# A change to a kernel

A Trainium2 kernel in Tile for eight cores. Each change is traced through the code before it is run; then its result is given, and at the end why.

## The reference

~~~python
import jax, jax.numpy as jnp
from jax import lax
import numpy as np
D_MODEL = 1024
BATCH = 1
SEQ = 1024
DEPTH = 1
FOURIER_GROUPS = 4
FOURIER_GROUP_DIM = 128
D_FOURIER = FOURIER_GROUPS * FOURIER_GROUP_DIM
D_CONV = D_MODEL
CONV_WIDTH = 3
N_BRANCHES = 2
D_IN_PROJ = D_FOURIER + 3 * D_CONV + N_BRANCHES * D_MODEL
N_EXPERTS = 16
EC_CAPACITY = 2
D_EXPERT = 2048
N_MOD = 6
RMS_EPS = 1e-6
kernel_name = "hybrid_fourier_shortconv_ecmoe_block"
def rms_norm(x, g):
    xf = x.astype(jnp.float32)
    y = xf * lax.rsqrt(jnp.mean(xf * xf, axis=-1, keepdims=True) + RMS_EPS)
    return (y * g.astype(jnp.float32)).astype(x.dtype)
def modulate(h, shift, scale):
    return h * (1 + scale[:, None, :]) + shift[:, None, :]
def fourier_mix(u):
    b, s, _ = u.shape
    ug = u.reshape(b, s, FOURIER_GROUPS, FOURIER_GROUP_DIM).astype(jnp.float32)
    f = jnp.fft.fftn(ug, axes=(1, 3), norm="ortho")
    return jnp.real(f).reshape(b, s, D_FOURIER).astype(u.dtype)
def centred_conv3(u, w):
    s = u.shape[1]
    up = jnp.pad(u, ((0, 0), (1, 1), (0, 0)))
    return up[:, 0:s] * w[0] + up[:, 1:s + 1] * w[1] + up[:, 2:s + 2] * w[2]
def expert_choice_moe(h, w_router, b_router, w_gate_e, w_up_e, w_down_e):
    b, s, d = h.shape
    cap = EC_CAPACITY * s // N_EXPERTS
    logits = jnp.einsum('bsd,de->bse', h, w_router).astype(jnp.float32) + b_router.astype(jnp.float32)
    probs = jax.nn.softmax(logits, axis=-1)
    vals, idx = lax.top_k(jnp.swapaxes(probs, 1, 2), cap)
    xe = jax.vmap(lambda hb, ib: hb[ib])(h, idx)
    a = jnp.einsum('becd,edf->becf', xe, w_gate_e)
    u = jnp.einsum('becd,edf->becf', xe, w_up_e)
    y = jnp.einsum('becf,efd->becd', jax.nn.silu(a) * u, w_down_e)
    y = y * vals[..., None].astype(y.dtype)
    return jax.vmap(lambda yb, ib: jnp.zeros((s, d), yb.dtype).at[ib.reshape(-1)].add(yb.reshape(-1, d)))(y, idx)
def setup_float32(seed: int = 0) -> dict:
    key = jax.random.key(0)
    ks = jax.random.split(key, 20)
    f32 = jnp.float32
    nrm = lambda k, shape, scale: (jax.random.normal(k, shape, f32) * scale).astype(f32)
    D = D_MODEL
    return {
        "x": nrm(ks[0], (BATCH, SEQ, D), 1.0),
        "c": nrm(ks[1], (BATCH, D), 1.0),
        "w_ada": nrm(ks[2], (DEPTH, D, N_MOD * D), 0.5 * D ** -0.5),
        "b_ada": nrm(ks[3], (DEPTH, N_MOD * D), 0.02),
        "g_norm_mix": 1.0 + nrm(ks[4], (DEPTH, D), 0.02),
        "w_in": nrm(ks[5], (DEPTH, D, D_IN_PROJ), D ** -0.5),
        "b_gate": nrm(ks[6], (DEPTH, N_BRANCHES * D), 0.02),
        "w_fourier": nrm(ks[7], (DEPTH, D_FOURIER, D), D_FOURIER ** -0.5),
        "w_conv": nrm(ks[8], (DEPTH, CONV_WIDTH, D_CONV), CONV_WIDTH ** -0.5),
        "w_conv_out": nrm(ks[9], (DEPTH, D_CONV, D), D_CONV ** -0.5),
        "w_o": nrm(ks[10], (DEPTH, D, D), D ** -0.5),
        "g_norm_moe": 1.0 + nrm(ks[11], (DEPTH, D), 0.02),
        "w_router": nrm(ks[12], (DEPTH, D, N_EXPERTS), D ** -0.5),
        "b_router": nrm(ks[13], (DEPTH, N_EXPERTS), 0.01),
        "w_gate_e": nrm(ks[14], (DEPTH, N_EXPERTS, D, D_EXPERT), D ** -0.5),
        "w_up_e": nrm(ks[15], (DEPTH, N_EXPERTS, D, D_EXPERT), D ** -0.5),
        "w_down_e": nrm(ks[16], (DEPTH, N_EXPERTS, D_EXPERT, D), D_EXPERT ** -0.5),
        "g_final": 1.0 + nrm(ks[17], (D,), 0.02),
    }
def reference_float32(x, c, w_ada, b_ada, g_norm_mix, w_in, b_gate, w_fourier, w_conv, w_conv_out, w_o,
              g_norm_moe, w_router, b_router, w_gate_e, w_up_e, w_down_e, g_final):
    D = D_MODEL
    c_act = jax.nn.silu(c)
    for l in range(DEPTH):
        mod = jnp.einsum('bd,dm->bm', c_act, w_ada[l]) + b_ada[l]
        shift_m, scale_m, gate_m, shift_f, scale_f, gate_f = jnp.split(mod, N_MOD, axis=-1)
        h = modulate(rms_norm(x, g_norm_mix[l]), shift_m, scale_m)
        p = jnp.einsum('bsd,dk->bsk', h, w_in[l])
        o1 = D_FOURIER
        o2 = o1 + D_CONV
        o3 = o2 + D_CONV
        o4 = o3 + D_CONV
        u_f = p[..., :o1]
        v, b_g, c_g = p[..., o1:o2], p[..., o2:o3], p[..., o3:o4]
        g_logits = p[..., o4:] + b_gate[l]
        gate_a = jax.nn.sigmoid(g_logits[..., :D])
        gate_b = jax.nn.sigmoid(g_logits[..., D:])
        y_a = jnp.einsum('bsk,kd->bsd', fourier_mix(u_f), w_fourier[l])
        y_b = jnp.einsum('bsk,kd->bsd', b_g * centred_conv3(c_g * v, w_conv[l]), w_conv_out[l])
        z = gate_a * y_a + gate_b * y_b
        mix_out = jnp.einsum('bsd,de->bse', z, w_o[l])
        x = x + gate_m[:, None, :] * mix_out
        h2 = modulate(rms_norm(x, g_norm_moe[l]), shift_f, scale_f)
        moe_out = expert_choice_moe(h2, w_router[l], b_router[l], w_gate_e[l], w_up_e[l], w_down_e[l])
        x = x + gate_f[:, None, :] * moe_out
    return rms_norm(x, g_final)
_drawn_inputs = setup_float32
def setup_float32(seed=0):
    import zlib
    import numpy as np
    out = dict(_drawn_inputs(seed))
    spreads = {}
    factors = {'b_ada': 2.846,
     'g_norm_mix': 7.05,
     'b_gate': 8.0,
     'g_norm_moe': 53.294,
     'b_router': 64.0,
     'g_final': 8.56,
     'w_fourier': 3.914}
    for name, (base, spread) in spreads.items():
        noise = np.random.default_rng([zlib.crc32(name.encode()), seed]).standard_normal(out[name].shape)
        drawn = base * np.exp(spread * noise) if base else spread * noise
        out[name] = __import__('jax').numpy.asarray(drawn.astype(out[name].dtype))
    for name, factor in factors.items():
        out[name] = (out[name] * factor).astype(out[name].dtype)
    return out
def setup_inputs():
    return {k: jnp.asarray(v).astype(jnp.bfloat16) for k, v in setup_float32(0).items()}
def reference(**inputs):
    out = reference_float32(**{k: v.astype(jnp.float32) for k, v in inputs.items()})
    return jax.tree.map(lambda v: v.astype(jnp.bfloat16), out)
~~~

## The kernel

This version passes the check below. Parts that the changes do not touch are left out, as marked.

~~~python
import contextlib
import numpy as np
# ... lines 3 to 8 stand in the diff
I32 = mybir.dt.int32
ALU = mybir.AluOpType
ACT = mybir.ActivationFunctionType
AX = mybir.AxisListType
# ... lines 13 to 27 stand in the diff
    return {
        "w_ada": (None, None, CORES),
# ... lines 30 to 34 left out
def _tables():
# ... lines 36 to 38 left out
    dft = np.zeros((2, 128, 2, 4, 512), np.float64)
# ... lines 40 to 55 left out
    for r, st in enumerate((2.0**23, 2.0**16, 2.0**9)):
# ... lines 57 to 76 left out
def _body(tc, ins, outs):
    nc = tc.nc
    pe, dve, act, pool_e, sp = nc.tensor, nc.vector, nc.scalar, nc.gpsimd, nc.sync
# ... lines 80 to 86 left out
    pid = nc.partition_id()
    x = ins["x"][0]
    sync_dep = mybir.DependencyInfo(mybir.DependencyClass.Sync, mybir.DependencyReason.DATA)
    def after(inst, gate):
# ... lines 91 to 96 stand in the diff
        def R(name, shape, dt):
            kb = OFF[name] if name in OFF else OFF[name.rstrip("0123456789")]
# ... lines 99 to 110 stand in the diff
            n_mark[0] += 1
            return pool_e.memset(marks[:, n_mark[0] - 1:n_mark[0]], 0.0)
        cst = K("cst", [128, 8, 128], BF)
        cf = K("cf", [128, 18], F32)
        sel = K("sel", [48, 2, 128], BF)
        oh = K("oh", [8, 8, 128], BF)
        ident, cosd, sind, triu, iota, ones, id_16th, id_x16 = (cst[:, i, :] for i in range(8))
        sgn = cf[:, 16:17]
# ... lines 119 to 130 stand in the diff
        small = K("small", [128, 16], F32)
        one1 = K("one1", [1, 8], BF)
# ... lines 133 to 142 stand in the diff
        win = R("win", [128, 8, 768], BF)
        dft = R("dft", [128, 2, 4, 512], BF)
        xm = R("xm", [128, 1024], BF)
        g2 = R("g2", [128, 1024], BF)
        wa = ins["w_ada"][0].rearrange("(p k) n -> p k n", p=128)
        wi = ins["w_in"][0].rearrange("(k p) n -> p k n", p=128)
# ... lines 149 to 153 left out
        sp.dma_start(out=xm[:], in_=x[bass.ds(pid * 128, 128), :])
# ... lines 155 to 162 left out
        pool_e.dma_start(out=cf[:], in_=d_f[bass.ds(pid, 1), :, :].rearrange("o p c -> p (o c)"))
        pool_e.dma_start(out=grow[:], in_=ins["g_norm_mix"][0, :].rearrange("(k p) -> k p", k=8))
# ... lines 165 to 171 left out
        chunks = {}
        loads = []
        def load_chunk(gate=None):
            j = len(loads)
            e, kind, i = order[j]
            if place[j] == "W":
                w = wpool.tile([128, 4096], BF, name=f"w{kind}{e}{i}", tag="w", bufs=NW)
            else:
                w = rpool.tile([128, 4096], BF, name=f"w{kind}{e}{i}", offset=place[j] * 1024)
            if kind == "d":
                d = sp.dma_start(
                    out=w[:].rearrange("p (k n) -> p k n", k=4),
                    in_=ins["w_down_e"][0, e, i * 512:(i + 1) * 512, :].rearrange("(k p) n -> p k n", p=128))
            else:
                src = ins["w_gate_e" if kind == "g" else "w_up_e"][0, e]
                d = sp.dma_start(
                    out=w[:].rearrange("p (k n) -> p k n", k=8),
                    in_=src[:, i * 512:(i + 1) * 512].rearrange("(k p) n -> p k n", p=128))
            if gate is not None:
                after(d, gate)
            if j >= 2:
                after(d, loads[j - 2])
            loads.append(d)
            chunks[e, kind, i] = w
# ... lines 196 to 202 stand in the diff
        ss = K("ss", [128, 4], F32)
        junk = R("junk", [128, 1024], BF)
        xh = R("xh", [128, 1024], F16)
        xT = R("xT", [128, 8, 128], F16)
        act.activation(sc[:], ccol[:], ACT.Sigmoid)
        dve.tensor_tensor(cT[:], sc[:], ccol[:], ALU.mult)
        act.activation(junk[:, 0:576], xm[:, 0:576], ACT.Square, accum_out=ss[:, 0:1])
        dve.scalar_tensor_tensor(junk[:, 576:1024], xm[:, 576:1024], 1.0, xm[:, 576:1024], ALU.mult, ALU.mult, accum_out=ss[:, 1:2])
        dve.tensor_copy(id16[:], ident)
        dve.tensor_tensor(ss[:, 2:3], ss[:, 0:1], ss[:, 1:2], ALU.add)
# ... lines 213 to 231 stand in the diff
        act.copy(row[:, 384:768], pr[1][0:1, 0:384])
        inc = cc.remote_dma_broadcast_einops(rows8[:], row[:], remote_sem=cc.sems[0], repeat="R p f -> S (R p) f")
        cc.wait_inc(cc.sems[0], inc, acquire=[rows8[:]])
        inc = cc.remote_dma_broadcast_einops(hB[:], xT[:, 4:8, :].rearrange("p k t -> p (k t)"), remote_sem=cc.sems[2], repeat="R p f -> S p R f")
        cc.wait_inc(cc.sems[2], inc, acquire=[hB[:]])
# ... lines 237 to 251 stand in the diff
            sp.dma_start(out=wo[:, 4 * i:4 * i + 4, :], in_=ins["w_o"][0, 512 * i:512 * (i + 1), :].rearrange("(k p) n -> p k n", p=128))
        sp.dma_start(out=wr[:], in_=ins["w_router"][0].rearrange("(k p) e -> p k e", p=128))
        sp.dma_start(out=br[:], in_=ins["b_router"][0:1, :])
        wfo = R("wfo", [128, 4, 1024], BF)
        wco = R("wco", [128, 8, 1024], BF)
        sp.dma_start(out=wfo[:], in_=ins["w_fourier"][0].rearrange("(k p) n -> p k n", p=128))
        for i in range(2):
            sp.dma_start(out=wco[:, 4 * i:4 * i + 4, :], in_=ins["w_conv_out"][0, 512 * i:512 * (i + 1), :].rearrange("(k p) n -> p k n", p=128))
        sp.dma_start(out=g2[:], in_=ins["g_norm_moe"][0, :].partition_broadcast(128))
        sp.dma_start(out=sel[:], in_=d_sel[bass.ds(pid, 1)].rearrange("o k e c -> k (o e) c"))
        sp.dma_start(out=gfin[:], in_=ins["g_final"][:].partition_broadcast(128))
# ... lines 263 to 266 left out
        th = thi[:].rearrange("p o e -> p (o e)")
        thf = thi[:].bitcast(F32)
# ... lines 269 to 277 stand in the diff
        pm = ps_sm("pm")
        for j in range(6):
            pe.matmul(pm[:, j * 8:(j + 1) * 8], rows8[:, j * 128:(j + 1) * 128], cf[0:8, 8:16], start=True, stop=True)
        modc = K("modc", [128, 8, 6], F32)
# ... lines 282 to 317 stand in the diff
                dve.tensor_scalar(tcv[:], cv[:, 0:1024], wcol[:, 0:1], None, ALU.mult)
            else:
                dve.scalar_tensor_tensor(tcv[:], cv[:, i:1024 + i], wcol[:, i:i + 1], tcv[:], ALU.mult, ALU.add)
        uu = R("uu", [128, 4, 128], BF)
        uh = R("uh", [128, 4, 128], F32)
        for idx, t in enumerate((4, 0, 5, 1, 6, 2, 7, 3)):
            pu = ps_sm(f"pu{t}")
            for k in range(8):
                pe.matmul(pu[:, 0:128], hv(k, t, t + 1).rearrange("p t c -> p (t c)"), win[:, k, 256:384], start=(k == 0), stop=(k == 7))
            if t >= 4:
                act.activation(uh[:, t - 4, :], pu[:, 0:128], ACT.Copy, scale=sgn)
            else:
                dve.tensor_tensor(uu[:, t, :], pu[:, 0:128], uh[:, t, :], ALU.add)
# ... lines 331 to 352 stand in the diff
        cc.wait_inc(cc.sems[3], inc, acquire=[rf[:]])
        r16 = R("r16", [8, 768], F16)
        dve.tensor_copy(r16[:], rows8[:])
        def seg_bcast(seg, emit):
            pos = seg * 1024
            end = pos + 1024
            while pos < end:
                rk = pos // 768
                n = min(end - pos, (rk + 1) * 768 - pos, 512)
                ps = ps_sm(f"sb{pos}")
                o = pos - rk * 768
                pe.matmul(ps[:, 0:n], oh[:, rk, :], r16[:, o:o + n], start=True, stop=True)
                c0 = pos - seg * 1024
                emit(slice(c0, c0 + n), ps[:, 0:n])
                pos += n
        gm = R("gm", [128, 1024], F16)
# ... lines 369 to 445 stand in the diff
        act.copy(x1T[:, 4:8, :], ptx[1][:, 4:8, :])
        dve.tensor_tensor(small[:, 2:3], small[:, 0:1], small[:, 1:2], ALU.add)
        dve.tensor_scalar(small[:, 2:3], small[:, 2:3], 0.25, 1e-6, ALU.mult, ALU.add)
        pool_e.tensor_tensor(small[:, 3:4], small[:, 2:3], mhalf[:], ALU.pow)
        pl = ps_sm("pl")
        for k in range(8):
            pe.matmul(pl[:, 0:16], x1T[:, k, :], a2w[:, k, :], start=(k == 0), stop=(k == 7))
        dve.tensor_scalar(small[:, 4:5], small[:, 3:4], 16.0, None, ALU.mult)
        r16s = small[:, 4:5]
        lg = K("lg", [128, 16], F32)
        dve.scalar_tensor_tensor(lg[:], pl[:, 0:16], r16s, rb[:], ALU.mult, ALU.add)
        nmx = small[:, 5:6]
# ... lines 458 to 466 stand in the diff
        dve.tensor_scalar(exi, exi, -4, 2, ALU.bitwise_and, ALU.bitwise_or)
        pcs = K("pcs", [128, 48], BF)
        pr1 = K("pr1", [128, 16], F32)
        dve.tensor_copy(pcs[:, 0:16], ex[:])
        dve.tensor_tensor(pr1[:], ex[:], pcs[:, 0:16], ALU.subtract)
        dve.tensor_copy(pcs[:, 16:32], pr1[:])
        dve.tensor_tensor(pcs[:, 32:48], pr1[:], pcs[:, 16:32], ALU.subtract)
        ptp = ps_tp("pt_p", BF)
# ... lines 475 to 504 stand in the diff
        kt = K("kt", [128, 8, 2], F32)
        bi = K("bi", [128, 2], I32)
# ... lines 507 to 511 left out
        jk0 = R("jk0", [128, 1024], BF)
        jk1 = R("jk1", [128, 1024], BF)
# ... lines 514 to 547 left out
        seg_bcast(5, lambda sl, ps: act.copy(gf[:, sl], ps))
        pref = K("pref", [128, 9, 4], F32)
        slot = K("slot", [128, 8, 2], F32)
        sa = K("sa", [128, 8, 2], F32)
        sb = K("sb", [128, 8, 2], F32)
        dve.tensor_copy(pref[:], ppv)
        dve.tensor_tensor(sa[:], pref[:, 0:8, 2:4], pref[:, 8:9, 0:2].to_broadcast([128, 8, 2]), ALU.add)
# ... lines 555 to 601 stand in the diff
        def a_transposes(e, i):
            pt = ps_tp(f"pta{e}{i}", BF)
# ... lines 604 to 674 stand in the diff
~~~

## The check

Each version is built for the chip and then run in the instruction-level simulator with its race detector on. The run must end, and the outputs must be finite and agree with the reference within bounds. A version can fail by a data race, a semaphore race, a deadlock, NaN or inf, wrong values, a read of memory that it has not written, or a refusal by the build. The simulator fills memory that was never written with NaN and refuses most reads of bytes that still belong to an earlier tile. Tile gives a tile its slot at its first write; tiles of one tag take their slots in the order in which the code first writes them, while other ready work may be reordered; a deadlock over slots is found when the kernel is built.

## Change 1, to the kernel above

~~~diff
--- before.py
+++ after.py
@@ -3,6 +3,8 @@
 import ml_dtypes
 import concourse.bass as bass
 from concourse import mybir
+from concourse.libnrt import PhysicalAddress
+from concourse.replica_groups import get_dma_mask_from_physical, logical_to_physical_core_id
 BF = mybir.dt.bfloat16
 F16 = mybir.dt.float16
 F32 = mybir.dt.float32
@@ -13,15 +15,15 @@
 G8 = [list(range(8))]
 CORES = ("core_a", "core_b", "hbm")
 OFF = {
-    "wada": 0, "wfo": 0, "rfi": 8, "aT": 0, "actb": 4, "P": 8,
-    "xT": 12, "xh": 14, "junk": 16, "wco": 12, "psA": 12, "psB": 20, "psC": 24,
-    "win": 28, "dft": 40, "h2a": 28, "every": 28, "y": 44,
-    "hA": 48, "hB": 56, "prA": 48, "prB": 56, "prC": 60,
+    "wada": 0, "wfo": 0, "rfi": 8, "r16": 10, "aT": 0, "actb": 4, "P": 8,
+    "xT": 12, "xh": 14, "junk": 16, "wco": 12, "yeB0": 12, "yeB1": 20,
+    "win": 28, "dft": 40, "h2a": 28, "yeA0": 28, "yeA1": 36, "y": 44,
+    "hA": 48, "hB": 56, "every": 48,
     "wo": 64,
-    "sg": 80, "scv": 84, "sf": 86, "jk0": 80, "jk1": 82, "PT": 80, "pall": 84,
+    "sga": 80, "sgb": 82, "scv": 84, "sf": 86, "jk0": 80, "jk1": 82, "PT": 80, "pall": 84,
     "csb": 87, "cv": 91, "tcv": 96, "uu": 100, "uh": 101, "fcs": 103, "row": 96,
-    "r16": 10, "gm": 91, "z": 87, "zT": 89, "h2": 87, "x1h": 93, "x1T": 89,
-    "t1": 96, "t2": 100, "sil0": 87, "sil1": 89, "xe": 91, "fin": 91,
+    "gm": 91, "zT": 87, "a2r": 89, "xr": 87, "h2": 89, "x1T": 93, "xf": 96,
+    "t1": 96, "t2": 100, "Pw": 100, "sil0": 87, "sil1": 89, "xe": 91,
     "xm": 107, "g2": 109,
 }
 def input_shard_spec():
@@ -91,6 +93,7 @@
         tc.add_manual_dep(inst.ins, gate.ins.name, sync_dep, reason="pace")
     with contextlib.ExitStack() as es:
         keep = es.enter_context(tc.sbuf_pool(name="keep", bufs=1))
+        pmm = es.enter_context(tc.psum_pool(name="pmm", bufs=1))
         psum = es.enter_context(tc.psum_pool(name="psum", bufs=1))
         rpool = es.enter_context(tc.sbuf_pool(name="rpool", bufs=1))
         wpool = es.enter_context(tc.sbuf_pool(name="wpool", bufs=1))
@@ -99,12 +102,20 @@
             return rpool.tile(shape, dt, name=name, offset=int(kb * 1024))
         def K(name, shape, dt):
             return keep.tile(shape, dt, name=name)
+        n_mm = [0]
         def ps_mm(name):
-            return psum.tile([128, 2, 512], F32, name=name, tag="mm", bufs=2)
+            n_mm[0] += 1
+            return pmm.tile([128, 512], F32, name=name, offset=(n_mm[0] % 4) * 2048)
         def ps_tp(name, dt=F16):
             return psum.tile([128, 8, 128], dt, name=name, tag="tp", bufs=2)
         def ps_sm(name):
             return psum.tile([128, 512], F32, name=name, tag="sm", bufs=2)
+        wz = K("wz", [128, 512], BF)
+        dve.memset(wz[:], 0.0)
+        def warm(n):
+            ps = ps_mm(f"warm{n_mm[0]}")
+            for _ in range(n):
+                pe.matmul(ps[:], wz[:, 0:128], wz[:], start=True, stop=True)
         marks = K("marks", [1, 8], F32)
         n_mark = [0]
         def mark():
@@ -119,12 +130,14 @@
         c4 = cf[:, 17:18].bitcast(I32)
         id16 = K("id16", [128, 128], F16)
         rows8 = K("rows8", [8, 768], F32)
-        rg = K("rg", [128, 8, 256], F16)
+        rga = K("rga", [128, 8, 128], F16)
+        rgb = K("rgb", [128, 8, 128], F16)
+        slr = K("slr", [128, 8, 2], F32)
         rc = K("rc", [128, 8, 128], F16)
         rf = K("rf", [128, 8, 64], BF)
-        a2 = K("a2", [128, 1024], F32)
-        b2 = K("b2", [128, 1024], F32)
-        gf = K("gf", [128, 1024], F32)
+        a2 = K("a2", [128, 1024], F16)
+        b2 = K("b2", [128, 1024], F16)
+        gf = K("gf", [128, 1024], F16)
         gfin = K("gfin", [128, 1024], BF)
         xhi = K("xhi", [128, 1024], F16)
         xlo = K("xlo", [128, 1024], F16)
@@ -133,10 +146,8 @@
         mhalf = K("mhalf", [128, 1], F32)
         ccol = K("ccol", [128, 8], BF)
         grow = K("grow", [8, 128], BF)
-        g2row = K("g2row", [8, 128], BF)
+        vrow = K("vrow", [13, 128], BF)
         bada = K("bada", [1, 768], BF)
-        bg = K("bg", [1, 2, 128], BF)
-        wcv = K("wcv", [3, 128], BF)
         wr = K("wr", [128, 8, 16], BF)
         br = K("br", [1, 16], BF)
         wada = R("wada", [128, 8, 768], BF)
@@ -196,7 +207,7 @@
         hA = R("hA", [128, 8, 512], F16)
         hB = R("hB", [128, 8, 512], F16)
         hh = (hA, hB)
-        cc_cm = tc.collective(replica_groups=G8, shared_outs=[rows8[:], hA[:], hB[:], rg[:], rc[:], rf[:]], sems=6)
+        cc_cm = tc.collective(replica_groups=G8, shared_outs=[rows8[:], hA[:], hB[:], rga[:], rgb[:], rc[:], rf[:]], sems=7)
         cc = cc_cm.__enter__()
         sc = K("sc", [128, 8], F32)
         cT = K("cT", [128, 8], F16)
@@ -213,19 +224,22 @@
         dve.tensor_scalar(ss[:, 2:3], ss[:, 2:3], 1.0 / 1024, 1e-6, ALU.mult, ALU.add)
         pool_e.tensor_tensor(ss[:, 3:4], ss[:, 2:3], mhalf[:], ALU.pow)
         dve.tensor_scalar(xh[:], xm[:], ss[:, 3:4], None, ALU.mult)
+        row = R("row", [1, 768], F32)
+        pr = [ps_sm("pr0"), ps_sm("pr1")]
+        def matvec(ks):
+            for k in ks:
+                for n in range(2):
+                    pe.matmul(pr[n][0:1, 0:384], cT[:, k:k + 1], wada[:, k, n * 384:(n + 1) * 384], start=(k == 0), stop=False)
+        warm(9)
+        matvec((0, 1))
         pt = ps_tp("pt_x")
         for k in range(8):
             pe.transpose(pt[:, k, :], xh[:, k * 128:(k + 1) * 128], id16[:])
         act.copy(xT[:, 0:4, :], pt[:, 0:4, :])
         dve.tensor_copy(xT[:, 4:8, :], pt[:, 4:8, :])
-        incs = []
         inc = cc.remote_dma_broadcast_einops(hA[:], xT[:, 0:4, :].rearrange("p k t -> p (k t)"), remote_sem=cc.sems[1], repeat="R p f -> S p R f")
         cc.wait_inc(cc.sems[1], inc, acquire=[hA[:]])
-        row = R("row", [1, 768], F32)
-        pr = [ps_sm("pr0"), ps_sm("pr1")]
-        for k in range(8):
-            for n in range(2):
-                pe.matmul(pr[n][0:1, 0:384], cT[:, k:k + 1], wada[:, k, n * 384:(n + 1) * 384], start=(k == 0), stop=False)
+        matvec(range(2, 8))
         for n in range(2):
             pe.matmul(pr[n][0:1, 0:384], one1[0:1, 0:1], bada[0:1, n * 384:(n + 1) * 384], start=False, stop=True)
         dve.tensor_copy(row[:, 0:384], pr[0][0:1, 0:384])
@@ -237,15 +251,15 @@
         mk = mark()
         after(load_win(1), mk)
         load_win(2)
-        sp.dma_start(out=wcv[:], in_=ins["w_conv"][0, :, bass.ds(pid * 128, 128)])
-        sp.dma_start(out=g2row[:], in_=ins["g_norm_moe"][0, :].rearrange("(k p) -> k p", k=8))
+        sp.dma_start(out=vrow[8:11, :], in_=ins["w_conv"][0, :, bass.ds(pid * 128, 128)])
+        sp.dma_start(out=vrow[0:8, :], in_=ins["g_norm_moe"][0, :].rearrange("(k p) -> k p", k=8))
+        for h in range(2):
+            sp.dma_start(out=vrow[11 + h:12 + h, :], in_=ins["b_gate"][0:1, bass.ds(pid * 128 + 1024 * h, 128)])
         sp.dma_start(out=dft[:], in_=d_dft[bass.ds(pid % 2, 1), :, :, :, :].rearrange("o p c t k -> p (o c) t k"))
         load_win(5)
         sp.dma_start(out=cst[:, 1:8, :], in_=d_cst[:, 1:8, :])
         load_win(3)
         load_win(4)
-        for h in range(2):
-            sp.dma_start(out=bg[:, h, :], in_=ins["b_gate"][0:1, bass.ds(pid * 128 + 1024 * h, 128)])
         sp.dma_start(out=oh[:], in_=d_oh[:].rearrange("r p c -> p r c"))
         wo = R("wo", [128, 8, 1024], BF)
         for i in range(2):
@@ -269,9 +283,11 @@
         thfe = thf.rearrange("p o e -> p (o e)")
         ptg = ps_tp("pt_g", BF)
         pe.transpose(ptg[:, 0, 0:8], grow[:], ident[0:8, 0:8])
-        gT = K("gT", [128, 2, 8], F32)
+        gT = K("gT", [128, 8], F32)
+        vT = K("vT", [128, 13], F32)
         wcol = K("wcol", [128, 3], F32)
-        dve.tensor_copy(gT[:, 0, :], ptg[:, 0, 0:8])
+        dve.tensor_copy(gT[:], ptg[:, 0, 0:8])
+        warm(9)
         dve.memset(M[:], 0.0)
         dve.memset(bas[0][:], 0.0)
         dve.tensor_scalar(th, bas[0][:], cf[:, 0:1], None, ALU.add)
@@ -282,36 +298,35 @@
         dve.tensor_copy(modc[:], pm[:, 0:48].rearrange("p (j r) -> p r j", j=6))
         modf = modc[:].rearrange("p r j -> p (r j)")
         am = K("am", [128, 8], F32)
-        dve.scalar_tensor_tensor(am[:], modf[:, 8:16], 1.0, gT[:, 0, :], ALU.add, ALU.mult)
+        dve.scalar_tensor_tensor(am[:], modf[:, 8:16], 1.0, gT[:], ALU.add, ALU.mult)
         def hv(k, lo=0, hi=8):
             return hh[k // 4][:, lo:hi, (k % 4) * 128:(k % 4 + 1) * 128]
         for k in range(8):
-            if k % 3 == 1:
+            if k % 4 == 1:
                 act.activation(hv(k), hv(k), ACT.Identity, bias=modf[:, k:k + 1], scale=am[:, k:k + 1])
             else:
                 dve.tensor_scalar(hv(k), hv(k), am[:, k:k + 1], modf[:, k:k + 1], ALU.mult, ALU.add)
         def tok4(ap):
             return ap.rearrange("p (t c) -> p t c", t=4)
         def chan(j, name):
-            ps = ps_mm(name)
-            for k in range(8):
+            ps = [ps_mm(f"{name}{n}") for n in range(2)]
+            for k in (0, 2, 1, 3, 4, 6, 5, 7):
                 for n in range(2):
-                    pe.matmul(tok4(ps[:, n, :]), win[:, k, j * 128:(j + 1) * 128], hv(k, 4 * n, 4 * n + 4), start=(k == 0), stop=(k == 7))
+                    pe.matmul(tok4(ps[n][:]), win[:, k, j * 128:(j + 1) * 128], hv(k, 4 * n, 4 * n + 4), start=(k == 0), stop=(k == 7))
             return ps
         pc = chan(0, "pc")
         csb = R("csb", [128, 1024], F32)
         for n in range(2):
-            act.copy(csb[:, n * 512:(n + 1) * 512], pc[:, n, :])
+            act.copy(csb[:, n * 512:(n + 1) * 512], pc[n][:])
         pv = chan(1, "pv")
         cv = R("cv", [128, 1026], F32)
         dve.memset(cv[:, 0:1], 0.0)
         dve.memset(cv[:, 1025:1026], 0.0)
         for n in range(2):
-            dve.tensor_tensor(cv[:, 1 + n * 512:513 + n * 512], pv[:, n, :], csb[:, n * 512:(n + 1) * 512], ALU.mult)
-        pe.transpose(ptg[:, 1, 0:8], g2row[:], ident[0:8, 0:8])
-        pe.transpose(ptg[:, 2, 0:3], wcv[:], ident[0:3, 0:3])
-        dve.tensor_copy(gT[:, 1, :], ptg[:, 1, 0:8])
-        dve.tensor_scalar(wcol[:], ptg[:, 2, 0:3], 2.0**-6, None, ALU.mult)
+            dve.tensor_tensor(cv[:, 1 + n * 512:513 + n * 512], pv[n][:], csb[:, n * 512:(n + 1) * 512], ALU.mult)
+        pe.transpose(ptg[:, 1, 0:13], vrow[:], ident[0:13, 0:13])
+        dve.tensor_copy(vT[:], ptg[:, 1, 0:13])
+        dve.tensor_scalar(wcol[:], vT[:, 8:11], 2.0**-6, None, ALU.mult)
         tcv = R("tcv", [128, 1024], F32)
         def conv_step(i):
             if i == 0:
@@ -331,22 +346,23 @@
                 if idx < 6:
                     conv_step(idx // 2)
         fcs = R("fcs", [128, 2, 512], BF)
-        pf = ps_mm("pf")
         for i in range(2):
+            pf = ps_mm(f"pf{i}")
             for st in range(4):
-                pe.matmul(pf[:, i, :], uu[:, st, :], dft[:, i, st, :], start=(st == 0), stop=(st == 3))
-            act.copy(fcs[:, i, :], pf[:, i, :])
-        sg = R("sg", [128, 8, 256], F16)
+                pe.matmul(pf[:], uu[:, st, :], dft[:, i, st, :], start=(st == 0), stop=(st == 3))
+            act.copy(fcs[:, i, :], pf[:])
+        sga = R("sga", [128, 8, 128], F16)
+        sgb = R("sgb", [128, 8, 128], F16)
         scv = R("scv", [128, 8, 128], F16)
         sf = R("sf", [128, 8, 64], BF)
         pb = chan(5, "pb")
         scvf = scv[:].rearrange("p s f -> p (s f)")
         for n in range(2):
-            dve.tensor_tensor(scvf[:, n * 512:(n + 1) * 512], pb[:, n, :], tcv[:, n * 512:(n + 1) * 512], ALU.mult)
+            dve.tensor_tensor(scvf[:, n * 512:(n + 1) * 512], pb[n][:], tcv[:, n * 512:(n + 1) * 512], ALU.mult)
         pf2 = ps_mm("pf2")
-        pe.matmul(pf2[:, 0, :], cosd, fcs[:, 0, :], start=True, stop=False)
-        pe.matmul(pf2[:, 0, :], sind, fcs[:, 1, :], start=False, stop=True)
-        act.copy(sf[:].rearrange("p s f -> p (s f)"), pf2[:, 0, :])
+        pe.matmul(pf2[:], cosd, fcs[:, 0, :], start=True, stop=False)
+        pe.matmul(pf2[:], sind, fcs[:, 1, :], start=False, stop=True)
+        act.copy(sf[:].rearrange("p s f -> p (s f)"), pf2[:])
         inc = cc.remote_dma_broadcast_einops(rc[:], scv[:], remote_sem=cc.sems[4], rearrange="R p S f -> S p R f")
         cc.wait_inc(cc.sems[4], inc, acquire=[rc[:]])
         inc = cc.remote_dma_broadcast_einops(rf[:], sf[:], remote_sem=cc.sems[3], rearrange="R p S f -> S p R f")
@@ -369,77 +385,71 @@
         seg_bcast(2, lambda sl, ps: act.copy(gm[:, sl], ps))
         for k in range(8):
             dve.tensor_tensor(wo[:, k, :].bitcast(F16), wo[:, k, :], gm[:], ALU.mult)
-        for t in range(8):
-            pu = ps_sm(f"pq{t}")
-            for k in range(8):
-                pe.matmul(pu[:, 0:256], hv(k, t, t + 1).rearrange("p t c -> p (t c)"), win[:, k, 384:640], start=(k == 0), stop=False)
-            pe.matmul(pu[:, 0:256], ones[0:1, :], bg[0:1, :, :].rearrange("p a b -> p (a b)"), start=False, stop=True)
-            act.activation(sg[:, t, :], pu[:, 0:256], ACT.Sigmoid)
-        inc = cc.remote_dma_broadcast_einops(rg[:], sg[:], remote_sem=cc.sems[5], rearrange="R p S f -> S p R f")
-        cc.wait_inc(cc.sems[5], inc, acquire=[rg[:]])
+        def gate(j, name, dst, recv, sem, bias):
+            pg = chan(j, name)
+            for n in range(2):
+                act.activation(dst[:, 4 * n:4 * n + 4, :], tok4(pg[n][:]), ACT.Sigmoid, bias=bias)
+            inc = cc.remote_dma_broadcast_einops(recv[:], dst[:], remote_sem=sem, rearrange="R p S f -> S p R f")
+            cc.wait_inc(sem, inc, acquire=[recv[:]])
+        gate(3, "pga", sga, rga, cc.sems[5], vT[:, 11:12])
+        gate(4, "pgb", sgb, rgb, cc.sems[6], vT[:, 12:13])
         cc_cm.__exit__(None, None, None)
         mk = mark()
-        for j in range(3):
+        for j in range(4):
             load_chunk(mk if j == 0 else None)
-        act.activation(small[:, 15:16], sg[:, 7, 0:1], ACT.Exp)
+        act.activation(small[:, 15:16], mhalf[:], ACT.Exp)
         rfi = R("rfi", [128, 4, 64, 2], BF)
         dve.tensor_copy(rfi[:], rf[:].rearrange("p (g h) j -> p g j h", h=2))
-        py = []
-        for n in range(2):
-            ps = ps_mm(f"py{n}")
-            for k in range(8):
-                pe.matmul(ps[:, 0, :], rc[:, k, :], wco[:, k, n * 512:(n + 1) * 512], start=(k == 0), stop=(k == 7))
-            for g in range(4):
-                pe.matmul(ps[:, 1, :], rfi[:, g, :, :].rearrange("p j h -> p (j h)"), wfo[:, g, n * 512:(n + 1) * 512], start=(g == 0), stop=(g == 3))
-            py.append(ps)
         a2c = K("a2c", [128, 8], F32)
         sf16 = K("sf16", [128, 8], F16)
         a2w = K("a2w", [128, 8, 16], F16)
         rb = K("rb", [128, 16], F32)
-        dve.scalar_tensor_tensor(a2c[:], modf[:, 32:40], 1.0, gT[:, 1, :], ALU.add, ALU.mult)
+        dve.scalar_tensor_tensor(a2c[:], modf[:, 32:40], 1.0, vT[:, 0:8], ALU.add, ALU.mult)
         dve.tensor_copy(sf16[:], modf[:, 24:32])
         for k in range(8):
             dve.tensor_scalar(a2w[:, k, :], wr[:, k, :], a2c[:, k:k + 1], None, ALU.mult)
+        t1 = R("t1", [128, 1024], F32)
+        t2 = R("t2", [128, 1024], F32)
+        zT = R("zT", [128, 8, 128], F16)
+        t1v, t2v = (t[:].rearrange("p (m c) -> p m c", m=8) for t in (t1, t2))
+        pya = [ps_mm(f"pya{h}") for h in range(2)]
+        pyb = [ps_mm(f"pyb{h}") for h in range(2)]
+        for h in range(2):
+            for m in range(4):
+                for g in range(4):
+                    c0 = (4 * h + m) * 128
+                    pe.matmul(pya[h][:, m * 128:(m + 1) * 128], wfo[:, g, c0:c0 + 128], rfi[:, g, :, :].rearrange("p j h -> p (j h)"), start=(g == 0), stop=(g == 3))
+            dve.scalar_tensor_tensor(t1v[:, 4 * h:4 * h + 4, :], tok4(pya[h][:]), 0.0625, rga[:, 4 * h:4 * h + 4, :], ALU.mult, ALU.mult)
+        for h in range(2):
+            for m in range(4):
+                for k in range(8):
+                    c0 = (4 * h + m) * 128
+                    pe.matmul(pyb[h][:, m * 128:(m + 1) * 128], wco[:, k, c0:c0 + 128], rc[:, k, :], start=(k == 0), stop=(k == 7))
+            hs = slice(4 * h, 4 * h + 4)
+            dve.scalar_tensor_tensor(t2v[:, hs, :], tok4(pyb[h][:]), 4.0, rgb[:, hs, :], ALU.mult, ALU.mult)
+            dve.tensor_tensor(zT[:, hs, :], t1v[:, hs, :], t2v[:, hs, :], ALU.add)
+        px = [ps_mm(f"px{m}") for m in range(2)]
+        for m in range(2):
+            pe.matmul(px[m][:], id_16th, xm[:, m * 512:(m + 1) * 512], start=True, stop=False)
         prb = ps_sm("prb")
         for k in range(8):
             pe.matmul(prb[:, 0:16], sf16[:, k:k + 1].to_broadcast([128, 128]), wr[:, k, :], start=(k == 0), stop=False)
         pe.matmul(prb[:, 0:16], ones[0:1, :], br[:], start=False, stop=True)
         act.copy(rb[:], prb[:, 0:16])
-        seg_bcast(3, lambda sl, ps: act.copy(b2[:, sl], ps))
-        z = R("z", [128, 1024], F16)
-        t1 = R("t1", [128, 1024], F32)
-        t2 = R("t2", [128, 1024], F32)
-        zT = R("zT", [128, 8, 128], F16)
-        ptz = [ps_tp("pt_z0"), ps_tp("pt_z1")]
-        v4 = "p (r c) -> p r c"
-        for n in range(2):
-            sl = slice(n * 512, (n + 1) * 512)
-            dve.scalar_tensor_tensor(t2[:, sl].rearrange(v4, r=4), py[n][:, 0, :].rearrange(v4, r=4), 4.0, rg[:, 4 * n:4 * n + 4, 128:256], ALU.mult, ALU.mult)
-            dve.scalar_tensor_tensor(t1[:, sl].rearrange(v4, r=4), py[n][:, 1, :].rearrange(v4, r=4), 0.0625, rg[:, 4 * n:4 * n + 4, 0:128], ALU.mult, ALU.mult)
-            dve.tensor_tensor(z[:, sl], t1[:, sl], t2[:, sl], ALU.add)
-            for k in range(4 * n, 4 * n + 4):
-                pe.transpose(ptz[n][:, k, :], z[:, k * 128:(k + 1) * 128], id16[:])
-            act.copy(zT[:, 4 * n:4 * n + 4, :], ptz[n][:, 4 * n:4 * n + 4, :])
-            if n == 0:
-                px = ps_mm("px")
-                for m in range(2):
-                    pe.matmul(px[:, m, :], id_16th, xm[:, m * 512:(m + 1) * 512], start=True, stop=False)
-                for m in range(2):
-                    for k in range(4):
-                        pe.matmul(px[:, m, :], zT[:, k, :], wo[:, k, m * 512:(m + 1) * 512].bitcast(F16), start=False, stop=False)
-        for m in range(2):
-            for k in range(4, 8):
-                pe.matmul(px[:, m, :], zT[:, k, :], wo[:, k, m * 512:(m + 1) * 512].bitcast(F16), start=False, stop=(k == 7))
-        cc2_cm = tc.collective(replica_groups=G8, shared_outs=[R("h2a", [128, 8, 1024], F16)[:], R("pall", [48, 8, 128], BF)[:]], sems=2)
+        for kk in range(2):
+            for m in range(2):
+                for k in range(4 * kk, 4 * kk + 4):
+                    pe.matmul(px[m][:], zT[:, k, :], wo[:, k, m * 512:(m + 1) * 512].bitcast(F16), start=False, stop=(k == 7))
+        h2a = R("h2a", [128, 8, 1024], F16)
+        pall = R("pall", [48, 8, 128], BF)
+        cc2_cm = tc.collective(replica_groups=G8, shared_outs=[h2a[:], pall[:], slr[:]], sems=3)
         cc2 = cc2_cm.__enter__()
-        h2a, pall = cc2.shared_outs[0], cc2.shared_outs[1]
-        seg_bcast(4, lambda sl, ps: dve.scalar_tensor_tensor(a2[:, sl], ps, 1.0, g2[:, sl], ALU.add, ALU.mult))
         x1T = R("x1T", [128, 8, 128], F16)
         ptx = [ps_tp("pt_x0"), ps_tp("pt_x1")]
         for n in range(2):
             sl = slice(n * 512, (n + 1) * 512)
-            dve.tensor_copy(xhi[:, sl], px[:, n, :])
-            act.activation(t2[:, sl], px[:, n, :], ACT.Square, accum_out=small[:, n:n + 1])
+            dve.tensor_copy(xhi[:, sl], px[n][:])
+            act.activation(t2[:, sl], px[n][:], ACT.Square, accum_out=small[:, n:n + 1])
             for k in range(4 * n, 4 * n + 4):
                 pe.transpose(ptx[n][:, k, :], xhi[:, k * 128:(k + 1) * 128], id16[:])
         dve.tensor_copy(x1T[:, 0:4, :], ptx[0][:, 0:4, :])
@@ -458,9 +468,16 @@
         dve.tensor_reduce(nmx, lg[:], AX.X, ALU.max, negate=True)
         ex = K("ex", [128, 16], F32)
         act.activation(ex[:], lg[:], ACT.Exp, bias=nmx, accum_out=small[:, 6:7])
-        act.activation(small[:, 14:15], ex[:, 0:1], ACT.Silu)
-        h2 = R("h2", [128, 1024], F16)
-        dve.scalar_tensor_tensor(t1[:, 0:512], px[:, 0, :], r16s, a2[:, 0:512], ALU.mult, ALU.mult)
+        seg_bcast(3, lambda sl, ps: act.copy(b2[:, sl], ps))
+        xr = R("xr", [128, 1024], F16)
+        for n in range(2):
+            act.activation(xr[:, n * 512:(n + 1) * 512], px[n][:], ACT.Copy, scale=r16s)
+        a2r = R("a2r", [128, 1024], F16)
+        seg_bcast(4, lambda sl, ps: act.copy(a2r[:, sl], ps))
+        xf = R("xf", [128, 1024], F32)
+        for n in range(2):
+            act.copy(xf[:, n * 512:(n + 1) * 512], px[n][:])
+        act.activation(small[:, 14:15], mhalf[:], ACT.Silu)
         dve.reciprocal(small[:, 7:8], small[:, 6:7])
         dve.tensor_scalar(ex[:], ex[:], small[:, 7:8], 1e-30, ALU.mult, ALU.max)
         exi = ex[:].bitcast(I32)
@@ -475,30 +492,26 @@
         pe.transpose(ptp[0:48, 0, :], pcs[:], ident)
         pT = K("pT", [48, 128], BF)
         dve.tensor_copy(pT[:], ptp[0:48, 0, :])
-        inc = cc2.remote_dma_broadcast_einops(pall, pT[:], remote_sem=cc2.sems[0], repeat="R p f -> S p R f")
-        cc2.wait_inc(cc2.sems[0], inc, acquire=[pall])
+        inc = cc2.remote_dma_broadcast_einops(pall[:], pT[:], remote_sem=cc2.sems[0], repeat="R p f -> S p R f")
+        cc2.wait_inc(cc2.sems[0], inc, acquire=[pall[:]])
+        h2 = R("h2", [128, 1024], F16)
+        dve.scalar_tensor_tensor(a2[:], a2r[:], 1.0, g2[:], ALU.add, ALU.mult)
+        dve.tensor_tensor(h2[:], xr[:], a2[:], ALU.mult)
+        dve.tensor_tensor(h2[:], h2[:], b2[:], ALU.add)
+        inc = cc2.remote_dma_broadcast_einops(h2a[:], h2[:], remote_sem=cc2.sems[1], repeat="R p f -> S p R f")
+        cc2.wait_inc(cc2.sems[1], inc, acquire=[h2a[:]])
         mk = mark()
-        load_chunk(mk)
-        dve.tensor_tensor(h2[:, 0:512], t1[:, 0:512], b2[:, 0:512], ALU.add)
-        dve.scalar_tensor_tensor(t1[:, 512:1024], px[:, 1, :], r16s, a2[:, 512:1024], ALU.mult, ALU.mult)
-        dve.tensor_tensor(h2[:, 512:1024], t1[:, 512:1024], b2[:, 512:1024], ALU.add)
-        inc = cc2.remote_dma_broadcast_einops(h2a, h2[:], remote_sem=cc2.sems[1], repeat="R p f -> S p R f")
-        cc2.wait_inc(cc2.sems[1], inc, acquire=[h2a])
-        cc2_cm.__exit__(None, None, None)
-        mk = mark()
+        pool_e.tensor_tensor(xlo[:], xf[:], xhi[:], ALU.subtract)
         nld = len(loads)
         while len(loads) < 13:
             load_chunk(mk if len(loads) == nld else None)
-        for n in range(2):
-            sl = slice(n * 512, (n + 1) * 512)
-            dve.tensor_tensor(xlo[:, sl], px[:, n, :], xhi[:, sl], ALU.subtract)
         kb = []
         for e in range(2):
-            ps = ps_mm(f"kb{e}")
+            ps = pmm.tile([128, 2, 512], F32, name=f"kb{e}", offset=e * 4096)
             for n in range(2):
                 pe.matmul(ps[:, n, :], sel[:, e, :], pall[:, 4 * n:4 * n + 4, :].rearrange("p r c -> p (r c)"), start=True, stop=True)
             kb.append(ps[:].rearrange("p n f -> p (n f)"))
-        pk = ps_tp("pk", F32) if False else ps_sm("pk")
+        pk = ps_sm("pk")
         for t in range(8):
             pe.matmul(pk[:, 2 * t:2 * t + 2], pall[:, t, :], sel[:, :, 0:1].rearrange("p e o -> p (e o)"), start=True, stop=True)
         keyc = K("keyc", [128, 8, 2], F32)
@@ -555,47 +568,56 @@
         dve.scalar_tensor_tensor(sb[:], pref[:, 0:8, 0:2], -1000.0, M[:, 0:8, 0:2], ALU.add, ALU.mult)
         dve.scalar_tensor_tensor(sa[:], sa[:], -1000.0, M[:, 0:8, 2:4], ALU.add, ALU.mult)
         dve.scalar_tensor_tensor(slot[:], sa[:], 1000.0, sb[:], ALU.add, ALU.add)
+        inc = cc2.remote_dma_broadcast_einops(slr[:], slot[:], remote_sem=cc2.sems[2], rearrange="R p S f -> S p R f")
+        cc2.wait_inc(cc2.sems[2], inc, acquire=[slr[:]])
+        cc2_cm.__exit__(None, None, None)
         P = R("P", [128, 2, 8, 128], BF)
         for e in range(2):
             for t in range(8):
                 dve.tensor_scalar(P[:, e, t, :], iota, slot[:, t, e:e + 1], None, ALU.is_equal)
         xe = R("xe", [128, 2, 8, 128], F16)
-        PT = R("PT", [128, 2, 8, 128], BF)
         val = K("val", [128, 2], F32)
         def gather(e):
-            ps = ps_mm(f"pg{e}")
             for kh in range(2):
+                ps = ps_mm(f"pg{e}{kh}")
                 for kk in range(4):
                     k = kh * 4 + kk
                     for t in range(8):
-                        pe.matmul(ps[:, kh, kk * 128:(kk + 1) * 128], h2a[:, t, k * 128:(k + 1) * 128], P[:, e, t, :], start=(t == 0), stop=(t == 7))
-                (dve.tensor_copy if kh else act.copy)(xe[:, e, 4 * kh:4 * kh + 4, :].rearrange("p k s -> p (k s)"), ps[:, kh, :])
+                        pe.matmul(ps[:, kk * 128:(kk + 1) * 128], h2a[:, t, k * 128:(k + 1) * 128], P[:, e, t, :], start=(t == 0), stop=(t == 7))
+                (dve.tensor_copy if kh else act.copy)(xe[:, e, 4 * kh:4 * kh + 4, :].rearrange("p k s -> p (k s)"), ps[:])
         def weights():
             pvl = ps_sm("pvl")
             for e in range(2):
                 for t in range(8):
                     pe.matmul(pvl[:, 2 * e:2 * e + 2], P[:, e, t, :], kv[:, t, e, :], start=(t == 0), stop=(t == 7))
             dve.tensor_reduce(val[:], pvl[:, 0:4].rearrange("p (e c) -> p e c", e=2), AX.X, ALU.add)
-        def p_transposes(e):
-            pt = ps_tp(f"ptP{e}", BF)
-            for t in range(8):
-                pe.transpose(pt[:, t, :], P[:, e, t, :], ident)
-            dve.tensor_copy(PT[:, e, :, :], pt[:])
+        PT = R("PT", [128, 8, 2, 128], BF)
+        def own_one_hots():
+            Pw = R("Pw", [128, 8, 2, 128], BF)
+            for r in range(8):
+                for e in range(2):
+                    dve.tensor_scalar(Pw[:, r, e, :], iota, slr[:, r, e:e + 1], None, ALU.is_equal)
+            return Pw
+        def own_transposes(Pw, h):
+            pt = ps_tp(f"ptP{h}", BF)
+            for r in range(4):
+                for e in range(2):
+                    pe.transpose(pt[:, 2 * r + e, :], Pw[:, 4 * h + r, e, :], ident)
+            dve.tensor_copy(PT[:, 4 * h:4 * h + 4, :, :].rearrange("p r e c -> p (r e) c"), pt[:])
         y = R("y", [128, 2, 1024], BF)
-        t1b = t1
         actb = {}
         aT = {}
         def gate_up(e, i):
             wg = chunks[e, "g", i][:].rearrange("p (k n) -> p k n", k=8)
             wu = chunks[e, "u", i][:].rearrange("p (k n) -> p k n", k=8)
-            pgu = ps_mm(f"pgu{e}{i}")
+            pgu = [ps_mm(f"pgu{e}{i}{q}") for q in range(2)]
             for q, w in ((0, wg), (1, wu)):
                 for k in range(8):
-                    pe.matmul(pgu[:, q, :], xe[:, e, k, :], w[:, k, :], start=(k == 0), stop=(k == 7))
+                    pe.matmul(pgu[q][:], xe[:, e, k, :], w[:, k, :], start=(k == 0), stop=(k == 7))
             sl = slice(i * 512, (i + 1) * 512)
             sil = R(f"sil{i % 2}", [128, 512], F32)
-            act.activation(sil[:], pgu[:, 0, :], ACT.Silu)
-            dve.tensor_tensor(actb[e][:, sl], pgu[:, 1, :], sil[:], ALU.mult)
+            act.activation(sil[:], pgu[0][:], ACT.Silu)
+            dve.tensor_tensor(actb[e][:, sl], pgu[1][:], sil[:], ALU.mult)
             for _ in range(2):
                 if len(loads) < 24:
                     load_chunk()
@@ -604,71 +626,96 @@
             for j in range(4):
                 pe.transpose(pt[:, j, :], actb[e][:, i * 512 + j * 128:i * 512 + (j + 1) * 128], ident)
             dve.tensor_copy(aT[e][:, 4 * i:4 * i + 4, :], pt[:, 0:4, :])
-        def down(e):
-            for n in range(2):
-                pd = ps_sm(f"pd{e}{n}")
-                for i in range(4):
-                    wd = chunks[e, "d", i][:].rearrange("p (k n) -> p k n", k=4)
-                    for j in range(4):
-                        pe.matmul(pd[:], aT[e][:, 4 * i + j, :], wd[:, j, n * 512:(n + 1) * 512], start=(i == 0 and j == 0), stop=(i == 3 and j == 3))
-                sl = slice(n * 512, (n + 1) * 512)
-                dve.scalar_tensor_tensor(y[:, e, sl], pd[:], val[:, e:e + 1], gf[:, sl], ALU.mult, ALU.mult)
-            for _ in range(4):
-                if len(loads) < 24:
-                    load_chunk()
-        gather(0)
+        def send_y(e, n, coll, sem, ye):
+            inc = coll.remote_dma_broadcast_einops(ye[:], y[:, e, n * 512:(n + 1) * 512], remote_sem=sem, repeat="R p f -> S p R f")
+            coll.wait_inc(sem, inc, acquire=[ye[:]])
+        def down(e, n):
+            pd = ps_sm(f"pd{e}{n}")
+            for i in range(4):
+                wd = chunks[e, "d", i][:].rearrange("p (k n) -> p k n", k=4)
+                for j in range(4):
+                    pe.matmul(pd[:], aT[e][:, 4 * i + j, :], wd[:, j, n * 512:(n + 1) * 512], start=(i == 0 and j == 0), stop=(i == 3 and j == 3))
+            sl = slice(n * 512, (n + 1) * 512)
+            dve.scalar_tensor_tensor(y[:, e, sl], pd[:], val[:, e:e + 1], gf[:, sl], ALU.mult, ALU.mult)
         for e in range(2):
             actb[e] = R(f"actb{e}", [128, 2048], BF)
             aT[e] = R(f"aT{e}", [128, 16, 128], BF)
+            if e == 0:
+                gather(0)
             for i in range(4):
                 gate_up(e, i)
                 if i:
                     a_transposes(e, i - 1)
                 if e == 0 and i == 0:
                     weights()
+                if e == 0 and i == 1:
+                    Pw = own_one_hots()
             if e == 0:
                 gather(1)
-            else:
-                p_transposes(0)
-                p_transposes(1)
+                yeA = [R(f"yeA{n}", [128, 8, 512], BF) for n in range(2)]
+                cc3_cm = tc.collective(replica_groups=G8, shared_outs=[t[:] for t in yeA], sems=2)
+                cc3 = cc3_cm.__enter__()
+            else:
+                own_transposes(Pw, 0)
+                own_transposes(Pw, 1)
             a_transposes(e, 3)
-            down(e)
-        pieces = [("A", 0, 512), ("B", 512, 256), ("C", 768, 256)]
-        pst = [R(f"ps{c}", [128, 8, w], BF) for c, _, w in pieces]
-        prt = [R(f"pr{c}", [128, 8, w], BF) for c, _, w in pieces]
-        cc3_cm = tc.collective(replica_groups=G8, shared_outs=[p[:] for p in prt], sems=3)
-        cc3 = cc3_cm.__enter__()
-        for i, (_, c0, w) in enumerate(pieces):
-            for tt in range(4):
-                ps = ps_mm(f"pcb{i}{tt}")
-                for q in range(2):
-                    t = 2 * tt + q
-                    for e in range(2):
-                        pe.matmul(ps[:, q, 0:w], PT[:, e, t, :], y[:, e, c0:c0 + w], start=(e == 0), stop=(e == 1))
-                    (dve.tensor_copy if q else act.copy)(pst[i][:, t, :], ps[:, q, 0:w])
-            inc = cc3.remote_dma_broadcast_einops(prt[i][:], pst[i][:], remote_sem=cc3.sems[i], rearrange="R p S f -> S p R f")
-            cc3.wait_inc(cc3.sems[i], inc, acquire=[prt[i][:]])
-        cc3_cm.__exit__(None, None, None)
-        every = R("every", [128, 8, 1024], BF)
-        cc4_cm = tc.collective(replica_groups=G8, shared_outs=[every[:]], sems=1)
-        cc4 = cc4_cm.__enter__()
-        pz = ps_mm("pz")
-        pzf = pz[:].rearrange("p n f -> p (n f)")
-        for i, (_, c0, w) in enumerate(pieces):
-            sl = slice(c0, c0 + w)
-            pe.matmul(pzf[:, sl], id_x16, xhi[:, sl], start=True, stop=False)
-            pe.matmul(pzf[:, sl], id_x16, xlo[:, sl], start=False, stop=False)
+            if e == 0:
+                for n in range(2):
+                    down(e, n)
+                    send_y(e, n, cc3, cc3.sems[n], yeA[n])
+                cc3_cm.__exit__(None, None, None)
+                while len(loads) < 24:
+                    load_chunk()
+                yeB = [R(f"yeB{n}", [128, 8, 512], BF) for n in range(2)]
+                every = R("every", [128, 8, 1024], BF)
+                pool_e.memset(every[:, 1:8, :], 0.0)
+                cc4_cm = tc.collective(replica_groups=G8, shared_outs=[yeB[0][:], yeB[1][:], every[:]], sems=6)
+                cc4 = cc4_cm.__enter__()
+            else:
+                for n in range(2):
+                    down(e, n)
+                    send_y(e, n, cc4, cc4.sems[n], yeB[n])
+        tg = R("t1", [128, 1024], F32)
+        sq = R("t2", [128, 1024], F32)
+        pz = [ps_mm(f"pz{n}") for n in range(2)]
+        for n in range(2):
+            sl = slice(n * 512, (n + 1) * 512)
+            pe.matmul(pz[n][:], id_x16, xhi[:, sl], start=True, stop=False)
+            pe.matmul(pz[n][:], id_x16, xlo[:, sl], start=False, stop=False)
             for r in range(8):
-                pe.matmul(pzf[:, sl], ident, prt[i][:, r, :], start=False, stop=(r == 7))
-            act.activation(t2[:, sl], pzf[:, sl], ACT.Square, accum_out=small[:, 8 + i:9 + i])
-            dve.tensor_tensor(t1[:, sl], pzf[:, sl], gfin[:, sl], ALU.mult)
-        dve.tensor_reduce(small[:, 11:12], small[:, 8:11], AX.X, ALU.add)
+                pe.matmul(pz[n][:], PT[:, r, 0, :], yeA[n][:, r, :], start=False, stop=False)
+        for n in range(2):
+            sl = slice(n * 512, (n + 1) * 512)
+            for r in range(8):
+                pe.matmul(pz[n][:], PT[:, r, 1, :], yeB[n][:, r, :], start=False, stop=(r == 7))
+            act.activation(sq[:, sl], pz[n][:], ACT.Square, accum_out=small[:, 8 + n:9 + n])
+            dve.tensor_tensor(tg[:, sl], pz[n][:], gfin[:, sl], ALU.mult)
+        dve.tensor_tensor(small[:, 11:12], small[:, 8:9], small[:, 9:10], ALU.add)
         dve.tensor_scalar(small[:, 11:12], small[:, 11:12], 1.0 / 1024, 1e-6, ALU.mult, ALU.add)
         pool_e.tensor_tensor(small[:, 12:13], small[:, 11:12], mhalf[:], ALU.pow)
-        fin = R("fin", [128, 1024], BF)
-        act.activation(fin[:, 0:384], t1[:, 0:384], ACT.Copy, scale=small[:, 12:13])
-        dve.tensor_scalar(fin[:, 384:1024], t1[:, 384:1024], small[:, 12:13], None, ALU.mult)
-        inc = cc4.remote_dma_broadcast_einops(every[:], fin[:], remote_sem=cc4.sems[0], repeat="R p f -> S p R f")
-        cc4.wait_inc(cc4.sems[0], inc, acquire=[every[:]])
+        rn = small[:, 12:13]
+        NP = 4
+        W = 1024 // NP
+        cols = [slice(j * W, (j + 1) * W) for j in range(NP)]
+        for j in range(NP):
+            if j % 2:
+                act.activation(every[:, 0, cols[j]], tg[:, cols[j]], ACT.Copy, scale=rn)
+            else:
+                dve.tensor_scalar(every[:, 0, cols[j]], tg[:, cols[j]], rn, None, ALU.mult)
+        for arm in tc.SwitchCoreId([mybir.EngineType.Pool], n=128):
+            rank = arm.logical % 8
+            base = arm.logical - rank
+            def phys(r):
+                return logical_to_physical_core_id(base + r, arm.node_id_4, trn_type="TRN2")
+            if rank:
+                to = PhysicalAddress.from_phys(phys(0))
+                mask = get_dma_mask_from_physical(arm.pa.phys, phys(0))
+                for j in range(NP):
+                    cc4.remote_dma(every[:, rank, cols[j]], every[:, 0, cols[j]], remote_sem=cc4.sems[2 + j], pid=to.pnc, routing_id=to.rid, dma_engine_mask=mask)
+            else:
+                total = sum(bin(get_dma_mask_from_physical(phys(r), phys(0))).count("1") for r in range(1, 8))
+                for j in range(NP):
+                    cc4.wait_inc(cc4.sems[2 + j], total, acquire=[every[:, 1:8, cols[j]]])
         cc4_cm.__exit__(None, None, None)
-        sp.dma_start(out=out[0].rearrange("(r p) f -> p r f", r=8), in_=every[:])
+        for j in range(NP):
+            sp.dma_start(out=out[0, :, cols[j]].rearrange("(r p) f -> p r f", r=8), in_=every[:, :, cols[j]])
~~~

### Trace

1. Hunks in order.
- Imports `PhysicalAddress` and mask helpers.
- `OFF`: `yeA*` 28/36, `yeB*` 12/20, `every` 48, and new `sga`, `sgb`, `a2r`, `xr`, `xf`, `Pw`.
- PSUM pool `pmm` with four fixed banks; `wz` and `warm`.
- `rg` splits into `rga`/`rgb`; `slr` is new; `a2`, `b2`, `gf` become F16; `vrow` replaces three rows.
- `matvec` is split around the transposes; gates move to channel layout; z is formed already transposed.
- `xr`, `a2r`, `xf` drain `px`; `slr` is sent.
- `y` is sent instead of combined pieces; the tail gathers on rank 0 through `remote_dma`.

2. PSUM total. `pmm` takes 4 banks of 2048 bytes, `tp` 2 of 8·128·2 = 2048, `sm` 2 of 2048: eight banks, which is all there are. SBUF: `wz` adds 1 KiB and `slr` 64 B, while `a2`, `b2`, `gf` give back 6 KiB. Space falls.

3. Bank rotation. `n_mm` gives warm 1, 2; pc 3, 0; pv 1, 2; pf 3, 0; pb 1, 2; pf2 3; pga 0, 1; pgb 2, 3; pya 0, 1; pyb 2, 3; px 0, 1. `kb0` takes offset 0 (banks 0, 1) and `kb1` 4096 (banks 2, 3). Does `kb0` land on live `px`? Its last readers, `act.copy(xf...)` and the `xr` activation, stand before it in the code, and `xlo` now reads `xf`. Then pg0 takes 2, 3 and pgu 0, 1 onward; the last trips end with pz on 42, 43 = banks 2, 3. Each tile is drained before its bank's next user in code order.

4. `matvec((0, 1))` starts both `pr` groups, `pt_x` goes to a `tp` bank, then k = 2..7 accumulate and the `bada` matmul stops. The Trainium skill's PSUM page says a start flag clears bits over its own bank only; the transposes use another bank, so the sums survive.

5. `vrow[:]` is [13, 128]: rows 0-7 g2, 8-10 conv, 11-12 b_gate, all by DMA. Out is `ptg[:, 1, 0:13]`, an odd count. The PSUM page says an odd 2-byte transpose zeroes the half-word after it; that is element 13, never read. `wcol` takes 8:11, `a2c` 0:8, gate biases 11 and 12. Names and rows agree.

6. Gates. `chan(3)` reads win columns 384:512 and `chan(4)` 512:640, the old 384:640 pair. Output is [channel, token], so the bias is per partition, as an activation allows. The k order 0,2,1,3,4,6,5,7 still starts on 0 and stops on 7. After "R p S f -> S p R f", `rga[c, r, token]` holds channel tile r for own tokens.

7. z. `pya[h]` with lhsT `wfo[:, g, c0:c0+128]` gives [channel, token] for m = 0..3, where c0 runs 0, 128, 256, 384, then 512 and up for h = 1. Groups within one bank run one after another, each finished before the next start, so cleared bits do no harm. `t1v[:, m]` pairs with `rga[:, m]`, and `zT[:, k]` is the channel-major form that `wo[:, k]` needs. The factors 0.0625 and 4.0 are kept. In `px`, m = 0, 1 start with id_16th, k 0..3 then 4..7, stop at 7. Values agree.

8. Region overlaps. `xr` (87-89) follows `zT`, whose readers are the px matmuls that `xr` needs. `a2r` and `h2` share 89-91: does `h2` overwrite `a2r` too early? `dve.scalar_tensor_tensor(a2[:], a2r[:], ...)` reads it before the first write of `h2`, on the same engine under Tile's dependency. `xf` (96-100) follows `t1`, and `tg` follows `xf`. `Pw` (100-104) follows `t2` and precedes `sq`. `P` (8-12) covers `r16` (10-11.5); the last r16 read is `seg_bcast(5, ...)`, before it.

9. F16 terms: `xr` is px·16·rstd, of order 1; `a2` is near 53 times 1 plus scale; products stay in the hundreds, far below F16's limit. `h2` was F16 before, and the router still uses `xhi` with `a2w`, so selection is unchanged.

10. Own one-hots. `slr[p, r, e]` is rank r's slot for own token p, since slot[:, S, :] goes to S. `Pw[:, r, e, :]` compares it with iota; transposes fill index 2r+e for r = 0..3 of each half, and PT becomes [slot, r, e, token]. The sum over r of `PT[:, r, 0, :]` with `yeA[n][:, r, :]`, plus the e = 1 terms, is the MoE sum for own tokens. Stop comes at the last yeB, r = 7. `slr` is acquired before use.

11. `yeA` lies on `h2a` (28-44). `gather(1)` reads h2a before cc3 is entered, and cc3 lists yeA as shared, so its readiness follows those reads. `yeB` (12-28) and `every` (48-64) may lie on weight chunks. `place` and `order` are left out. Can this block for ever? All 24 loads are issued before `yeB` (4, 13, 21 after gate_up(0, 3), then 3 by the while loop). If an expert-1 chunk sits there, readiness waits for `down(1, n)`, whose PE matmuls wait on no cc4 receipt. Late, not cyclic, on the printed lines. A chunk placed over 28-44 after yeA would wait for the first pz matmuls; those unseen lines cannot be settled.

12. Tail. cc4 has 6 sems: 0, 1 for yeB and 2..5 for the four column pieces. `every[:, 1:8, :]` is memset before cc4 is entered, so no core reads unwritten bytes. Row 0 is written by ACT (j = 1, 3) and DVE (j = 0, 2). Rank r sends row 0 to rank 0's row r; rank 0 waits for the mask popcounts of r = 1..7 on each semaphore, one stream per sem and one final value, so no other increment meets that wait. The out DMA follows the acquire.

13. Suspicion: ranks 1-7 write their own row block first and zeros elsewhere to `out`. Is that compared? On rank 0 the rows are right, r·128+p. The lines that say which core's output counts are not printed. The memset to 0.0 keeps the others finite. This remains the open risk for wrong values.

14. Weighing. No certain fault was met. The riskiest new access is the remote write into rank 0's `every`, closed by the memset before cc4 is entered and by `cc4.wait_inc(cc4.sems[2 + j], total, ...)`. Remaining doubts are the other ranks' outputs and the unseen chunk placement. The forecast is that it passes.

Verdict before the run: it passes the check (chance of passing: 68 in 100).

### Result

The version passed the check.

## Why change 1 passed

A near version produced NaN or inf:

~~~text
concourse.bass_interp.WorkerFailure: Worker process crashed during simulation: 1 (exit code 1), 2 (exit code 1), 3 (exit code 1), 4 (exit code 1), 5 (exit code 1), 6 (exit code 1), 7 (exit code 1), 8 (exit code 1)
Worker 1 raised bass_rust.NonfiniteError: dt.float32@cf_122_set:[[18, 128], [1, 1]]_acted has 127 nonfinite elements, 99.21875%
(The other workers' errors are in this exception's `raised`, and on stderr.)
~~~

From that version to this one:

~~~diff
--- before.py
+++ after.py
@@ -398,5 +398,5 @@
         for j in range(4):
             load_chunk(mk if j == 0 else None)
-        act.activation(small[:, 15:16], cf[:, 0:1], ACT.Exp)
+        act.activation(small[:, 15:16], mhalf[:], ACT.Exp)
         rfi = R("rfi", [128, 4, 64, 2], BF)
         dve.tensor_copy(rfi[:], rf[:].rearrange("p (g h) j -> p g j h", h=2))
@@ -478,5 +478,5 @@
         for n in range(2):
             act.copy(xf[:, n * 512:(n + 1) * 512], px[n][:])
-        act.activation(small[:, 14:15], cf[:, 0:1], ACT.Silu)
+        act.activation(small[:, 14:15], mhalf[:], ACT.Silu)
         dve.reciprocal(small[:, 7:8], small[:, 6:7])
         dve.tensor_scalar(ex[:], ex[:], small[:, 7:8], 1e-30, ALU.mult, ALU.max)
@@ -669,4 +669,5 @@
                 yeB = [R(f"yeB{n}", [128, 8, 512], BF) for n in range(2)]
                 every = R("every", [128, 8, 1024], BF)
+                pool_e.memset(every[:, 1:8, :], 0.0)
                 cc4_cm = tc.collective(replica_groups=G8, shared_outs=[yeB[0][:], yeB[1][:], every[:]], sems=6)
                 cc4 = cc4_cm.__enter__()
~~~

The change replaces the operand of a throwaway activation. The earlier kernel had `act.activation(small[:, 15:16], sg[:, 7, 0:1], ACT.Exp)`. There the operand was a sigmoid, so Exp stayed small. With `sg` split into `sga` and `sgb`, a new operand is needed, and this version uses `mhalf[:]`. Its fill is left out, but it is the exponent in `pool_e.tensor_tensor(ss[:, 3:4], ss[:, 2:3], mhalf[:], ALU.pow)`, which forms an inverse square root. So it holds -0.5, and Exp gives about 0.61.

The near version read `cf[:, 0:1]`, the column added in `dve.tensor_scalar(th, bas[0][:], cf[:, 0:1], None, ALU.add)`. The message names `cf`, one column on 128 partitions (`[[18, 128], [1, 1]]_acted`), with 127 nonfinite values, 99.21875%. That fits a column of 0 on one partition and very large steps elsewhere. The table loop prints `2.0**23`, but its fill is left out, so this reading of the column's values is likely; that an activation of `cf` gave 127 nonfinite values is the message's own report. Exp of 0 is finite and the rest overflow. The diff also swaps the same operand of the Silu activation and adds the memset of `every`. Silu of a large positive value stays finite, and the message does not name `every`, so neither of these accounts for the error.

No printed line reads `small[:, 15:16]`; the instruction probably only brings in the Exp table early. The deciding rule comes from the check's text and the message: NaN or inf in an activation's result also fails, even in a scratch column.

On a chip. No chip run of this version is shown, and a pass in the simulator leaves that open.

The trace in hindsight. The forecast was right, but no step traced the line that decided the near version: step 1 omits the new operand of the Exp activation, and steps 8 and 9 check other buffers and ranges only. Step 1 is false where it lists `a2r` among the tiles that drain `px`: `a2r` copies the `ps_sm` tiles of `seg_bcast(4, ...)`, and only `xr` and `xf` of the three read `px`. Step 3 is false where it says "Each tile is drained before its bank's next user": the two `warm` tiles, in banks 1 and 2, have no reader at all. Its bank numbers recount correctly, through pz on 42 and 43, banks 2 and 3. The readers of `kb0` and `kb1` are in left-out lines. Step 11 leaned on the unseen `place` and `order`; its load count 4, 13, 21, 24 holds. The result settles, for the simulator, the chunk placement and step 13's doubt about the outputs of ranks 1 to 7.

To carry over. When a change swaps the input of a throwaway activation, check that the function stays finite on every partition of the new operand, since this check also stops on inf in an activation's scratch result.
